# A change to a kernel

A Trainium2 kernel in raw Bass. Each change is traced through the code before it is run; then its result is given, and at the end why.

## The inputs

From the reference program:

~~~python
D_MODEL = 1024
BATCH = 1
SEQ = 1024
DEPTH = 1
CHUNK = 64
D_MIX = D_MODEL
HEAD_DIM = 64
D_A = D_MIX // 2
D_B = D_MIX - D_A
N_HEADS_A = D_A // HEAD_DIM
N_HEADS_B = D_B // HEAD_DIM
N_IDX_HEADS = 16
IDX_DIM = 64
TOPK_MAX = 256
ROPE_THETA = 500000.0
ROT_DIM = HEAD_DIM // 4
IDX_ROT_DIM = IDX_DIM // 4
RET_THETA = 10000.0
Q_BLOCK = 128
N_GROUPS = 4
EXPERTS_PER_GROUP = 8
N_EXPERTS = N_GROUPS * EXPERTS_PER_GROUP
TOP_K_FINE = 2
D_EXPERT = D_MODEL // 2
MOE_BLOCK = 128
EPS = 1e-6
SPLITS = (D_A, D_A, D_A, N_IDX_HEADS * IDX_DIM, IDX_DIM, N_IDX_HEADS, D_B, D_B, D_B, D_B)
D_IN = sum(SPLITS)
kernel_name = 'hybrid_dsa_retention_hmoe_block'
_drawn_inputs = setup_inputs
def setup_inputs(seed: int = 0) -> dict:
    key = jax.random.key(seed)
    ks = jax.random.split(key, 16)
    nrm = jax.random.normal
    D = D_MODEL
    x = nrm(ks[0], (BATCH, SEQ, D), jnp.float32)
    c = nrm(ks[1], (BATCH, D), jnp.float32)
    offs = jax.random.randint(ks[2], (BATCH, 1), 0, 4096)
    positions = (offs + jnp.arange(SEQ)[None, :]).astype(jnp.int32)
    w_ada = nrm(ks[3], (DEPTH, D, 6 * D), jnp.float32) * (0.5 * D ** -0.5)
    b_ada = 0.01 * nrm(ks[4], (DEPTH, 6 * D), jnp.float32)
    g_norm_mix = 1.0 + 0.01 * nrm(ks[5], (DEPTH, D), jnp.float32)
    w_in = nrm(ks[6], (DEPTH, D, D_IN), jnp.float32) * D ** -0.5
    w_o = nrm(ks[7], (DEPTH, D_MIX, D), jnp.float32) * D_MIX ** -0.5
    g_norm_ffn = 1.0 + 0.01 * nrm(ks[8], (DEPTH, D), jnp.float32)
    w_router_group = nrm(ks[9], (DEPTH, D, N_GROUPS), jnp.float32) * D ** -0.5
    w_router_expert = nrm(ks[10], (DEPTH, N_GROUPS, D, EXPERTS_PER_GROUP), jnp.float32) * D ** -0.5
    w_up = nrm(ks[11], (DEPTH, N_EXPERTS, D, D_EXPERT), jnp.float32) * D ** -0.5
    w_gate = nrm(ks[12], (DEPTH, N_EXPERTS, D, D_EXPERT), jnp.float32) * D ** -0.5
    w_down = nrm(ks[13], (DEPTH, N_EXPERTS, D_EXPERT, D), jnp.float32) * D_EXPERT ** -0.5
    g_norm_final = 1.0 + 0.01 * nrm(ks[14], (D,), jnp.float32)
    return {'x': x, 'c': c, 'positions': positions, 'w_ada': w_ada, 'b_ada': b_ada,
            'g_norm_mix': g_norm_mix, 'w_in': w_in, 'w_o': w_o, 'g_norm_ffn': g_norm_ffn,
            'w_router_group': w_router_group, 'w_router_expert': w_router_expert,
            'w_up': w_up, 'w_gate': w_gate, 'w_down': w_down, 'g_norm_final': g_norm_final}
def setup_inputs(seed=0):
    import zlib
    import numpy as np
    out = dict(_drawn_inputs(seed))
    spreads = {}
    factors = {'g_norm_mix': 3.696, 'g_norm_ffn': 3.459, 'g_norm_final': 5.791}
    for name, (base, spread) in spreads.items():
        noise = np.random.default_rng([zlib.crc32(name.encode()), seed]).standard_normal(out[name].shape)
        drawn = base * np.exp(spread * noise) if base else spread * noise
        out[name] = jnp.asarray(drawn.astype(out[name].dtype))
    for name, factor in factors.items():
        out[name] = (out[name] * factor).astype(out[name].dtype)
    return out
~~~

## The kernel

This version passes the check below. Parts that the changes do not touch are left out, as marked.

~~~python
from contextlib import ExitStack
import numpy as np
import concourse.bass as bass
from concourse import mybir
F32 = mybir.dt.float32
F32R = mybir.dt.float32r
I32 = mybir.dt.int32
ALU = mybir.AluOpType
ACT = mybir.ActivationFunctionType
X_AXIS = mybir.AxisListType.X
P = 128
D = 1024
S = 1024
T = S // P
KD = D // P
HD = 64
# ... lines 17 to 21 left out
NE = NG * EPG
FE = 512
KF = FE // P
EPS = 1e-6
D_IN = 4688
MAX_ITEMS = 2 * S // P + NE
HALF = KD * FE // 2
TBL = MAX_ITEMS + 2
# ... lines 30 to 32 left out
B_SPEND = (6.0, 5.0, 6.0)
MIX_SPEND = 5.0
HEADS_SPEND = (2.4, 3.2, 0, 0, 0, 0, 0, 0)
# ... lines 36 to 41 stand in the diff
PI_LO = float(np.float32(TWO_PI - PI_HI - PI_MID))
PI_IN = 3.1415925
CHUNKS_A = (("qi0", 1536, 512), ("qi1", 2048, 512), ("kiwi", 2560, 80), ("qa", 0, 512),
# ... lines 45 to 51 left out
def constant_table():
    p = np.arange(P)
    parts = {}
    parts["ident"] = np.eye(P)
    parts["before"] = (p[:, None] < p[None, :])
    parts["causal"] = (p[None, :] >= p[:, None])
    inv_a = np.float32(500000.0) ** (-np.arange(8, dtype=np.float32) / np.float32(8))
    inv_b = np.float32(10000.0) ** (-np.arange(32, dtype=np.float32) / np.float32(32))
    parts["invf"] = np.tile(np.concatenate([inv_a, inv_b])[None], (P, 1))
    lg = np.log1p(-np.exp2(-5.0 - np.arange(HB)))
    parts["kfac"] = np.exp(-(p[:, None] + 1.0) * lg[None]) * HD ** -0.5
    parts["xi"] = np.exp((p[:, None] + 1.0) * lg[None])
    parts["carry"] = np.tile(np.repeat(np.exp(P * lg), HD)[None], (P, 1))
    parts["unseen"] = np.tile(np.where(p < HD, 1.0, 0.0)[:, None], (1, HD))
# ... lines 66 to 72 stand in the diff
        off += a.shape[1]
    return np.ascontiguousarray(np.concatenate([np.asarray(a, np.float32) for a in parts.values()], 1)), at
CONST, CONST_AT = constant_table()
class Own:
    def __init__(self, engine, step):
        self.engine, self.step, self.count = engine, step, {}
        self.last = None
    def go(self, instruction, sem=None):
        sem = sem or self.step
        instruction.then_inc(sem, 1)
        self.count[sem.name] = self.count.get(sem.name, 0) + 1
        self.last = (sem, self.count[sem.name])
    def wait(self):
        self.engine.wait_ge(*self.last)
    def __call__(self, instruction, sem=None):
        self.go(instruction, sem)
        self.wait()
def block_kernel(nc, x, ccol, pos, w_ada, b_cols, b_gt1, b_sc2, b_sh2, b_gt2, g_cols, g_ffn, g_final, w_in, w_o, w_router,
                 w_up, w_gate, w_down, const, out):
    ctx = ExitStack()
    with ctx:
        def sb(name, shape, dt=F32):
            return ctx.enter_context(nc.sbuf_tensor(name, shape, dt))
        def sem(name):
            return ctx.enter_context(nc.semaphore(name))
        def sems(name, n):
            return [sem(f"{name}{i}") for i in range(n)]
        q_dram = nc.dram_tensor("q_dram", (P, 4, S), F32).ap()
# ... lines 101 to 107 stand in the diff
        BIG = sb_before("BIG", [P, 24576])
        hT = BIG[:, 0:8192].rearrange("p (k s) -> p k s", k=KD)
        ring = [BIG[:, 8192 + 4096 * i:8192 + 4096 * (i + 1)].rearrange("p (k c) -> p k c", k=KD) for i in range(2)]
        qiT = BIG[:, 16384:24576].rearrange("p (j s) -> p j s", j=8)
        ada_slot = [BIG[:, 8192:16384].rearrange("p (k c) -> p k c", k=KD),
                    BIG[:, 16384:24576].rearrange("p (k c) -> p k c", k=KD)]
        ada_late = [BIG[:, a:a + 4096].rearrange("p (k c) -> p k c", k=KD) for a in (0, 4096, 20480)]
        wb = [ring[0], ring[1],
              BIG[:, 16384:20480].rearrange("p (k c) -> p k c", k=KD),
              BIG[:, 20480:24576].rearrange("p (k c) -> p k c", k=KD)]
        wo = BIG[:, 8192:16384].rearrange("p (k c) -> p k c", k=KD)
# ... lines 119 to 125 left out
        raw = sb("raw", [P, 6, HALF])
        whi = sb("whi", [P, 4, HALF], F32R)
        wlo = sb("wlo", [P, 4, HALF], F32R)
        gt2 = sb("gt2", [P, D])[:, :]
        hhi = sb("hhi", [P, KF, P], F32R)
        hlo = sb("hlo", [P, KF, P], F32R)
        sb("spare", [P, 4096])
        xhi = sb("xhi", [P, 2, KD, P], F32R)
        xlo = sb("xlo", [P, 2, KD, P], F32R)
        sb("spare2", [P, ACC_ALL - 4096])
        cst = sb("cst", [P, CONST.shape[1]])
        ones = sb("ones", [P, P])
        WK = sb("WK", [P, 10000])
        late_sum = [BIG[:, a:a + 512] for a in (17408, 17920)] + [WK[:, 512 * m:512 * m + 512] for m in range(4)]
        def c(name):
            a, b = CONST_AT[name]
            return cst[:, a:b]
        ident = c("ident")
        cc = sb("cc", [P, KD])
        bc = sb("bc", [P, 2, KD])
        gc = sb("gc", [P, KD])
        mod = sb("mod", [P, 2, KD])
        posi = sb("posi", [P, T], I32)
# ... lines 149 to 155 stand in the diff
        cosT, sinT, nsinT = tab[:, 0], tab[:, 1], tab[:, 2]
        def work(spec):
            out_, off = {}, 0
            for name, shape in spec:
                n = int(np.prod(shape))
                v = WK[:, off:off + n]
                if len(shape) == 2:
                    v = v.rearrange("p (a b) -> p a b", a=shape[0])
                elif len(shape) == 3:
                    v = v.rearrange("p (a b c) -> p a b c", a=shape[0], b=shape[1])
                out_[name] = v
                off += n
            assert off <= 10000, off
            return out_
        W0 = work([("sq", (D,)), ("mac", (2, D)), ("dg", (512,)), ("ang", (T, 40)), ("k", (T, 40)), ("r", (T, 40)), ("c", (T, 40))])
        WA = work([("tmp", (3, 512)), ("s1", (128,)), ("s2", (128,)), ("trq", (2, 512)), ("R", (3, 1024))])
        WB = work([("qA", (2, 512)), ("kA", (2, 512)), ("qB", (512,)), ("kB", (512,)), ("v", (2, 512)),
                   ("g", (2, 512)), ("qBD", (4, 2, P)), ("kT", (4, P)), ("st", (4, P)),
                   ("y", (2, 512)), ("sq", (512,))])
        WB["S"] = KV[:, 8192:9216].rearrange("p (h n) -> p h n", h=HB)
        Wk = KV[:, 9216:10240]
        m8 = sb("m8", [P, 8])[:, :]
        WC = work([("sums", (4, 512)), ("S", (3, 1024)), ("PT", (2, 512)),
                   ("y", (512,)), ("yb", (512,)), ("yT", (8, P)), ("bias01", (256,)), ("wr", (8 * 36,)),
                   ("sq", (D,))])
# ... lines 181 to 186 left out
        WC["h2T"] = WC["yT"]
        WR = work([("e1", (T, NE)), ("e2", (T, NE)), ("A", (T, NE)), ("pre", (T, NE)), ("V", (T, NE)),
                   ("tmp", (T, NE)), ("f", (T, 8)), ("f2", (T, 8)), ("o1", (T, 8)), ("o2", (T, 8)),
# ... lines 190 to 209 stand in the diff
        f_ms = [small[:, 55 + s:56 + s] for s in range(2)]
        f_rs = [small[:, 57 + s:58 + s] for s in range(2)]
        PS = ctx.enter_context(nc.psum_tensor("PS", [P, 8, 512], F32))
# ... lines 213 to 219 left out
        G = Signals()
# ... lines 221 to 232 left out
        LATE = (("gt1", 2), ("sc2", 4), ("sh2", 3), ("gt2", 5))
        LATE_SLOT = (0, 1, 2, 0, 2, 0, 2, 0)
# ... lines 235 to 237 left out
        def tile(t):
            return slice(P * t, P * (t + 1))
# ... lines 240 to 268 left out
        TAIL = 2
        GATE, DOWN, UP = (0, 1), (2, 3), (4, 5)
        def place(i, s, q):
            if s == TAIL:
                return 6 * i + (q - 4), q
            if isinstance(i, int) and i == 0:
                return (q, q) if q in GATE else (q - 2, q - 2)
            return 6 * i + (q - 2), (2 + 6 * s + q) % 4
        def known(i, below):
            return isinstance(i, int) and i < below
        PEELED = 3
        MOST_ROUNDS = (MAX_ITEMS - PEELED - 1) // 2
# ... lines 281 to 287 left out
        def count(rounds):
            return 2 * rounds + PEELED + 1
        block = ctx.enter_context(nc.Block())
        @block.sync
        def _(sp):
# ... lines 293 to 295 left out
            for t in range(T):
                sp.dma_start(xall[:, t, :], x_v[t]).then_inc(G(f"ld_x{t}"), 16)
            for s, part in enumerate((1, 0)):
                for h in range(2):
                    sp.dma_start(ada_slot[s][:, 4 * h:4 * h + 4], wada_v[:, part, 4 * h:4 * h + 4])\
                        .then_inc(G(f"slot{2 * s + h}"), 16)
# ... lines 302 to 336 left out
            for i in range(T):
# ... lines 338 to 340 left out
                if i >= 1:
                    sp.wait_ge(G("c_ytr"), i)
                sp.dma_start(WC["yb"], yb_dram[tile(i), :]).then_inc(G("ld_yb"), 16)
                if i >= 1:
                    sp.wait_ge(G("c_x1"), i)
                    sp.dma_start(x1_dram[tile(i - 1), :], WC["x"]).then_inc(G("st_x1"), 16)
# ... lines 347 to 350 left out
                    sp.dma_start(xn_dram[tile(i - 1), :], WC["sq"]).then_inc(G("st_xn"), 16)
                    sp.wait_ge(G("st_x1"), 16 * i)
# ... lines 353 to 358 left out
            sp.dma_start(gt2, b_gt2).then_inc(G("ld_gt2"), 16)
            sp.wait_ge(G("c_x1"), T)
            sp.dma_start(x1_dram[tile(T - 1), :], WC["x"]).then_inc(G("st_x1"), 16)
            sp.wait_ge(G("c_xn"), T)
            sp.dma_start(xn_dram[tile(T - 1), :], WC["sq"]).then_inc(G("st_xn"), 16)
            sp.wait_ge(G("st_x1"), 16 * T)
            sp.wait_ge(G("r_items"), 1)
            sp.wait_ge(G("b7_ready"), len(uses7))
            rounds = nc.sync.value_load(items[0:1, 63:64], min_val=1, max_val=MOST_ROUNDS)
            def half(item, i, s, q):
                expert = nc.sync.value_load(items[0:1, item:item + 1] if isinstance(item, int) else
                                            items[0:1, bass.ds(item, 1)], min_val=0, max_val=NE - 1)
                src = (wg_v, wd_v, wu_v)[q // 2][bass.ds(expert, 1)].squeeze(0)
                h = q % 2
                if q in DOWN:
# ... lines 374 to 376 left out
                if not known(i, 1) and not (known(i, 2) and q in DOWN):
                    sp.wait_ge(G("m_lo"), place(i - 1, 0, q)[0] + 1)
                sp.dma_start(dst, src).then_inc(G(f"ld_e{q}"), 16)
            def step(i, s, last):
                for q in GATE:
                    half(i, i, s, q)
                if not known(i, 1):
                    for q in DOWN:
                        half(i - 1, i, s, q)
                for q in UP:
                    half(i, i, s, q)
# ... lines 388 to 416 stand in the diff
            own(tt(small[:, 8:16], small[:, 0:8], expo[:, :], ALU.pow), G("pool_rstd"))
            for t in range(T):
# ... lines 419 to 425 left out
            def b_root(t):
                pool.wait_ge(G("b_ms"), t + 1)
                own(tt(small[:, 40:48], small[:, 32:40], expo[:, :], ALU.pow), G("b_rs"))
            for t in range(T):
# ... lines 430 to 435 left out
                own(tt(k3, k3, c("kfac").unsqueeze(2).to_broadcast([P, HB, HD]), ALU.mult), G("b_kr"))
                if t >= 1:
                    b_root(t - 1)
            def load_late(m):
                n, h = divmod(m, 2)
                slot = LATE_SLOT[m]
                if slot in LATE_SLOT[:m]:
                    pool.wait_ge(G("late_sum"), max(k for k in range(m) if LATE_SLOT[k] == slot) + 1)
                pool.dma_start(ada_late[slot], wada_v[:, LATE[n][1], :, 512 * h:512 * h + 512])\
                    .then_inc(G(f"ld_late{slot}"), 16)
# ... lines 446 to 453 left out
            for kind, n in order:
                for m in {("late", 0): (3, 4), ("mix", 0): (5,), ("late", 1): (6,), ("late", 2): (7,)}.get((kind, n), ()):
                    load_late(m)
# ... lines 457 to 475 stand in the diff
                    if not known(i, 1):
                        pool.wait_ge(G("m_xtr"), i)
# ... lines 478 to 503 stand in the diff
            own = Own(act, G("act_step"))
            A = nc.scalar.activation
            for t in range(T):
                act.wait_ge(G(f"ld_x{t}"), 16)
                own(A(W0["sq"], xall[:, t, :], ACT.Square, accum_out=small[:, 16 + t:17 + t]), G("act_sq"))
# ... lines 509 to 511 left out
            own.go(A(flat(sinT), flat(W0["r"]), ACT.Sin))
            own.go(A(flat(nsinT), flat(W0["r"]), ACT.Sin, scale=-1.0))
            own(A(flat(cosT), flat(W0["c"]), ACT.Sin), G("rope_tab"))
            for t in range(T):
                act.wait_ge(G("xt_ready"), t + 1)
# ... lines 517 to 529 stand in the diff
                act.wait_ge(G("a_proj"), u + 1)
                if name == "va":
# ... lines 532 to 536 left out
                        act.wait_ge(G("a_tr"), m - 2)
                    dst = WA["tmp"][:, m % 3, 0:w]
# ... lines 539 to 546 stand in the diff
                act.wait_ge(G("sc_ready"), u + 1)
                if u >= 3:
                    act.wait_ge(G("sc_acc"), u - 2)
                own.go(A(WA["R"][:, u % 3, 0:K], PS[:, b:b + 2, :].rearrange("p b c -> p (b c)")[:, 0:K], ACT.Relu),
# ... lines 551 to 553 left out
            def b_evacuate(t):
# ... lines 555 to 558 left out
                own.go(A(WB["qBD"][0:64, :, 0, :], pq[0:64], ACT.Copy))
                own.go(A(WB["qBD"][64:128, :, 1, :], pq[64:128], ACT.Copy), G("b_qbd"))
                act.wait_ge(G("b_trk"), t + 1)
                own.go(A(WB["kT"], PS[:, 5, :].rearrange("p (j n) -> p j n", j=4), ACT.Copy), G("b_kT"))
            act.wait_ge(G("sc_acc"), NU)
            for t in range(T):
# ... lines 565 to 568 left out
                own.go(A(WB["v"][:, t % 2], PS[:, 2, :], ACT.Copy), G("b_v"))
                act.wait_ge(G("b_proj"), 4 * t + 4)
                own.go(A(WB["g"][:, t % 2], PS[:, 3, :], ACT.Silu), G("b_g"))
# ... lines 572 to 575 left out
            for kind, i in order:
                if kind == "heads":
                    i, lo, hi = i
                    K = cols_of(i)
                    for h in range(lo, hi + 1):
                        u = HA * i + h
                        if h < hi:
                            act.wait_ge(G("c_soft"), u + 1)
                            S_ = WC["S"][:, u % 3, 0:K]
                            own.go(A(S_, S_, ACT.Exp, bias=nmax[:, u % 4:u % 4 + 1], scale=-1.0,
                                     accum_out=ssum[:, i % 2, h:h + 1]), G("c_exp"))
                        if h > lo:
                            for g in range(groups(i)):
# ... lines 589 to 593 left out
                                own.go(A(WC["PT"][:, n % 2, 0:w], PS[:, 4 + n % 2, 0:w], ACT.Copy), G("c_pt"))
                if kind == "mix":
                    act.wait_ge(G("c_ytr"), i + 1)
                    own.go(A(WC["yT"], PS[:, 4:6, :].rearrange("p b (k n) -> p (b k) n", k=4), ACT.Copy), G("c_yT"))
                if kind == "norm":
# ... lines 599 to 602 left out
                    own.go(A(WC["sq"], WC["x"], ACT.Square, accum_out=small[:, 52:53]), G("c_sq"))
                if kind == "route":
                    act.wait_ge(G("c_htr"), i + 1)
                    own.go(A(WC["h2T"], PS[:, 4:6, :].rearrange("p b (k n) -> p (b k) n", k=4), ACT.Copy), G("c_h2"))
            act.wait_ge(G("r_arg"), 1)
            own.go(A(flat(WR["cg"]), flat(WR["cg"]), ACT.Exp))
            own(A(WR["e2x"], WR["e2x"], ACT.Exp), G("r_exp"))
            act.wait_ge(G("r_done"), 1)
            rounds = nc.scalar.value_load(items[0:1, 63:64], min_val=1, max_val=MOST_ROUNDS)
            def high(i, s, q):
                n, slot = place(i, s, q)
                act.wait_ge(G(f"ld_e{q}"), 16 * i + 16 if q not in DOWN else 16 * i)
                if not (isinstance(n, int) and n < 4):
                    act.wait_ge(G("m_used"), n - 3)
                nc.scalar.activation(whi[:, slot], raw[:, q], ACT.Copy).then_inc(G("m_hi"), 1)
            def high_rows(i, s):
# ... lines 619 to 633 stand in the diff
                    .then_inc(G("m_hhi"), 1)
            def step(i, s, last):
                if not known(i, 1):
                    high_hidden(i - 1)
                high(i, s, UP[0])
                act.wait_ge(G("m_used"), place(i, s, GATE[1])[0] + 1)
                if not known(i, 1):
                    act.wait_ge(G("m_h"), i)
                nc.scalar.activation(WM["hs"], PS[:, 2, :], ACT.Silu).then_inc(G("m_silu"), 1)
                high(i, s, UP[1])
# ... lines 644 to 655 stand in the diff
            for q in GATE:
# ... lines 657 to 678 stand in the diff
            V = nc.vector
            def own_columns(bank, scratch, at, h, signal):
                s3 = scratch.rearrange("p (k n) -> p k n", k=4)
                own(V.tensor_tensor(s3, PS[:, bank, :].rearrange("p (k n) -> p k n", k=4),
                                    ident.unsqueeze(1).to_broadcast([P, 4, P]), ALU.mult), signal)
# ... lines 684 to 688 left out
            own(V.tensor_tensor(W0["ang"], posf[:, :].unsqueeze(2).to_broadcast([P, T, 40]),
                                c("invf").unsqueeze(1).to_broadcast([P, T, 40]), ALU.mult))
# ... lines 691 to 700 left out
            own(V.tensor_scalar(small[:, 0:8], small[:, 16:24], 1.0 / D, EPS, ALU.mult, ALU.add), G("dve_ms"))
            dve.wait_ge(G("pool_rstd"), 1)
            for t in range(T):
                own.go(V.tensor_scalar(xall[:, t, :], xall[:, t, :], small[:, 8 + t:9 + t], None, ALU.mult),
                       G("xn_ready"))
            for n in range(2 * KD):
                s, k = divmod(n, KD)
                mac = W0["mac"][:, s]
                if n % 4 == 0:
                    dve.wait_ge(G(f"slot{n // 4}"), 16)
# ... lines 711 to 779 left out
            own.wait()
# ... lines 781 to 806 left out
            def late_sums(parts):
                for m in parts:
                    slot = LATE_SLOT[m]
                    w_, total = ada_late[slot], late_sum[m % 6]
                    dve.wait_ge(G(f"ld_late{slot}"), 16 * LATE_SLOT[:m + 1].count(slot))
# ... lines 812 to 843 left out
            own.wait()
# ... lines 845 to 868 left out
                    own.go(V.tensor_tensor(WB["S"][:, 4 * half:4 * half + 4],
                                           PS[:, 6 + half, :].rearrange("p (h n) -> p h n", h=4),
                                           c("causal").unsqueeze(1).to_broadcast([P, 4, P]), ALU.mult),
                           G("b_sm") if half else None)
# ... lines 873 to 913 left out
            def negated_logits(u):
# ... lines 915 to 922 left out
                own.go(V.tensor_tensor_reduce(
                    out=WC["S"][:, u % 3, 0:K], in0=PS[:, b:b + 2, :].rearrange("p b c -> p (b c)")[:, 0:K],
                    in1=bias, scale=-HD ** -0.5, scalar=3.0e38, op0=ALU.add, op1=ALU.min,
                    accum_out=nmax[:, u % 4:u % 4 + 1]), G("c_soft"))
            negated_logits(0)
            negated_logits(1)
            for kind, i in order:
# ... lines 930 to 939 left out
                if kind == "late":
                    row = LATE[i][0]
# ... lines 942 to 953 left out
                if kind == "rows":
# ... lines 955 to 957 left out
                    if i >= 1:
                        dve.wait_ge(G("c_ytr"), i)
# ... lines 960 to 972 left out
                        own(V.tensor_tensor(WC["sq"][:, part], PS[:, 7, :], WC["gt1"][:, part], ALU.mult),
                            G("b7_free"))
# ... lines 975 to 981 left out
                    own(V.scalar_tensor_tensor(WC["sq"], WC["x"], small[:, 49:50], WC["sc2"], ALU.mult, ALU.mult))
                    own(V.tensor_tensor(WC["sq"], WC["sq"], WC["sh2"], ALU.add), G("c_xn"))
# ... lines 984 to 986 left out
            dve.wait_ge(G("st_x1"), 16 * T)
# ... lines 988 to 1014 left out
            for e, o in (("e1", "o1"), ("e2", "o2")):
                own(V.tensor_tensor(WR[e].rearrange("p t (g e) -> p t g e", g=NG),
                                    WR["G"].unsqueeze(3).to_broadcast([P, T, NG, EPG]),
                                    WR[o].unsqueeze(2).to_broadcast([P, T, NG, EPG]), ALU.mult))
            own(V.tensor_tensor(WR["A"], WR["e1"], WR["e2"], ALU.add))
            own(V.memset(WR["pre"][:, 0], 0.0))
            for t in range(1, T):
                own(V.tensor_tensor(WR["pre"][:, t], WR["pre"][:, t - 1], WR["A"][:, t - 1], ALU.add))
            own(V.tensor_tensor(WR["cnt"], WR["pre"][:, T - 1], WR["A"][:, T - 1], ALU.add), G("r_dve"))
# ... lines 1024 to 1028 left out
            for k in range(1, T):
                own(V.scalar_tensor_tensor(nb, WR["cnt"], float(P * k), nb, ALU.is_gt, ALU.add))
            own(V.tensor_copy(ends[:, 0], nb))
            for n, step in enumerate((1, 2, 4, 8, 16)):
# ... lines 1033 to 1036 left out
            it2 = WR["it"][0:1, 0:MAX_ITEMS * NE].rearrange("p (i e) -> p i e", i=MAX_ITEMS)
            own(V.tensor_tensor(it2, end[0:1].unsqueeze(1).to_broadcast([1, MAX_ITEMS, NE]),
                                c("iota")[0:1, 0:MAX_ITEMS].unsqueeze(2).to_broadcast([1, MAX_ITEMS, NE]),
                                ALU.is_le))
            own(V.tensor_reduce(WR["ef"][0:1, 0:MAX_ITEMS], it2, X_AXIS, ALU.add))
            own(V.tensor_scalar(WR["ef"][0:1, 0:MAX_ITEMS], WR["ef"][0:1, 0:MAX_ITEMS], float(NE - 1), None,
                                ALU.min))
            own(V.tensor_scalar(WR["h"][0:1, 0:MAX_ITEMS // 2], c("even")[0:1, :], end[0:1, NE - 1:NE], None,
                                ALU.is_lt))
            own(V.tensor_reduce(WR["h"][0:1, 32:33], WR["h"][0:1, 0:MAX_ITEMS // 2], X_AXIS, ALU.add))
            own(V.tensor_scalar(WR["h"][0:1, 32:33], WR["h"][0:1, 32:33], (PEELED + 1) / 2, None, ALU.subtract))
            own(V.tensor_copy(items[0:1, 0:MAX_ITEMS], WR["ef"][0:1, 0:MAX_ITEMS]))
            own(V.tensor_copy(items[0:1, 63:64], WR["h"][0:1, 32:33]), G("r_items"))
            own(V.tensor_tensor(WR["start"], end, nb, ALU.subtract))
            own(V.scalar_tensor_tensor(WR["V"], WR["start"].unsqueeze(1).to_broadcast([P, T, NE]), float(P), rank,
                                       ALU.mult, ALU.add))
# ... lines 1053 to 1059 stand in the diff
            it3 = WR["it"][:, 0:768].rearrange("p (r k) -> p r k", r=16)
            own(V.tensor_scalar(WR["h48"], c("iota")[:, 1:49], float(P), None, ALU.mult))
            own(V.tensor_tensor(it3, row16.unsqueeze(2).to_broadcast([P, 16, 48]),
# ... lines 1063 to 1078 stand in the diff
                dve.wait_ge(G("m_hi"), n + 1)
                V.tensor_tensor(wlo[:, slot], raw[:, q], whi[:, slot].bitcast(F32), ALU.subtract)\
                    .then_inc(G("m_lo"), 1)
            def low_rows(i, s):
                dve.wait_ge(G("m_xhi"), i + 1)
                V.tensor_tensor(xlo[:, s], PS[:, 0:2, :].rearrange("p b (k n) -> p (b k) n", k=4),
                                xhi[:, s].bitcast(F32), ALU.subtract).then_inc(G("m_xlo"), 1)
            def low_hidden(i):
# ... lines 1087 to 1096 stand in the diff
                low(i, s, UP[0])
                low(i, s, UP[1])
                if not last:
# ... lines 1100 to 1111 stand in the diff
            for q in GATE:
# ... lines 1113 to 1138 stand in the diff
            mm, tr = nc.tensor.matmul, nc.tensor.transpose
            def turn_rows(rows, bank):
                for k in range(KD):
                    last = tr(PS[:, bank + k // 4, P * (k % 4):P * (k % 4) + P], rows[:, P * k:P * k + P], ident)
# ... lines 1143 to 1150 left out
            for s in range(2):
                pe.wait_ge(G("mac_done"), s + 1)
                for h in range(2):
                    last = mm(PS[:, 2 * s + h, :], ones[:, :], W0["mac"][:, s, 512 * h:512 * h + 512], start=True,
# ... lines 1155 to 1281 left out
            for kind, i in order:
# ... lines 1283 to 1304 left out
                if kind == "late":
                    for h in range(2):
                        pe.wait_ge(G("late_sum"), 2 * i + h + 1)
                        bank7(("late", i, h))
                        mm(PS[:, 7, :], ones[:, :], late_sum[(2 * i + h) % 6], start=True, stop=True)\
                            .then_inc(G("b7_ready"), 1)
                if kind == "mix":
# ... lines 1312 to 1317 left out
                    last.then_inc(G("c_ytr"), 1)
                    pe.wait_ge(G("c_yT"), i + 1)
                    pe.wait_ge(G("ld_wo"), 16)
                    for h in range(2):
                        bank7(("mix", i, h))
                        for k in range(KD):
                            last = mm(PS[:, 7, :], WC["yT"][:, k, :], wo[:, k, 512 * h:512 * h + 512], start=(k == 0),
                                      stop=(k == KD - 1))
                        last.then_inc(G("b7_ready"), 1)
                if kind == "route":
                    pe.wait_ge(G("c_xn"), i + 1)
                    turn_rows(WC["sq"], 4).then_inc(G("c_htr"), 1)
# ... lines 1330 to 1332 left out
                    for k in range(KD):
                        last = mm(PS[:, 7, 0:36], WC["h2T"][:, k, :], WC["wr"][:, 36 * k:36 * k + 36],
                                  start=(k == 0), stop=(k == KD - 1))
                    last.then_inc(G("b7_ready"), 1)
            pe.wait_ge(G("r_dve"), 1)
            rank = PS[:, 0, 0:256]
            mm(rank, c("before"), WR["A"].rearrange("p t e -> p (t e)"), start=True, stop=False)
# ... lines 1340 to 1348 stand in the diff
                pe.wait_ge(G(f"ld_rows{s}"), 8 * (i - s) + 16)
                if not known(i, 1):
                    pe.wait_ge(G("m_xlo"), i)
                spread = WM["Xg"][:, s].rearrange("p (n k) -> p k n", k=KD)
                for k in range(KD):
                    last = tr(PS[:, k // 4, P * (k % 4):P * (k % 4) + P], spread[:, k], ident)
                last.then_inc(G("m_xtr"), 1)
            def split_product(out_, x_hi, x_lo, w_hi, w_lo, first, final):
                mm(out_, x_hi, w_hi, start=first, stop=False)
                mm(out_, x_hi, w_lo, start=False, stop=False)
                return mm(out_, x_lo, w_hi, start=False, stop=final)
            def rows_half(i, s, q, bank):
                n, slot = place(i, s, q)
                pe.wait_ge(G("m_lo"), n + 1)
                h = q % 2
                for k in range(4):
                    part = slice(512 * k, 512 * k + 512)
                    last = split_product(PS[:, bank, :], xhi[:, s, 4 * h + k], xlo[:, s, 4 * h + k],
                                         whi[:, slot, part], wlo[:, slot, part], h == 0 and k == 0, h == 1 and k == 3)
                last.then_inc(G("m_used"), 1)
            def turn_hidden(i):
                pe.wait_ge(G("m_h"), i + 1)
                spread = WM["h"].rearrange("p (n k) -> p k n", k=KF)
                for k in range(KF):
                    last = tr(PS[:, 4, P * k:P * k + P], spread[:, k], ident)
                last.then_inc(G("m_htr"), 1)
# ... lines 1375 to 1381 stand in the diff
                    pe.wait_ge(G("m_lo"), n + 1)
                    for h in range(2):
                        for k in range(2):
                            part = slice(1024 * k + 512 * h, 1024 * k + 512 * h + 512)
                            kk = 2 * (q % 2) + k
                            last = split_product(PS[:, 5 + h, :], hhi[:, kk], hlo[:, kk], whi[:, slot, part],
                                                 wlo[:, slot, part], kk == 0, kk == KF - 1)
                    last.then_inc(G("m_used"), 1)
            def step(i, s, last):
                pe.wait_ge(G("m_xlo"), i + 1)
                if not known(i, 1):
                    pe.wait_ge(G("m_silu"), i)
                rows_half(i, s, GATE[0], 2)
                if not known(i, 1):
# ... lines 1396 to 1399 left out
                if not known(i, 1):
                    down(i, s)
                    pe.wait_ge(G("m_h"), i)
# ... lines 1403 to 1405 left out
            steps(pe, rounds, step)
            turn_hidden(count(rounds) - 1)
            down(count(rounds), TAIL)
_OUT = "out_dram"
def kernel(**inputs):
    import concourse.bacc as _bacc
    from concourse.bass_utils import run_bass_kernel_spmd as _run
    a = {k: np.asarray(v) for k, v in inputs.items()}
    def cols(v):
        return v.reshape(KD, P).T
    b = a["b_ada"][0].reshape(6, D)
# ... lines 1417 to 1448 left out
~~~

## The check

Each version is built for the chip and then run in the instruction-level simulator with its race detector on. The run must end, and the outputs must be finite and agree with the reference within bounds. A version can fail by a data race, a semaphore race, a deadlock, NaN or inf, wrong values, a read of memory that it has not written, or a refusal by the build. The simulator fills memory that was never written with NaN and refuses most reads of bytes that still belong to an earlier tile.

## Change 1, to the kernel above

~~~diff
--- before.py
+++ after.py
@@ -36,6 +36,7 @@
 TAKEN = -3.4e38
 NEG_LOGIT = -1.0e30
 ROUND = 12582912.0
+NO_TOKEN = 4096
 TWO_PI = 2.0 * np.pi
 PI_HI = 6.28125
 PI_MID = float(np.float32(np.round((TWO_PI - PI_HI) * 2**20) / 2**20))
@@ -66,7 +67,7 @@
     parts["desc"] = np.tile(np.arange(8, 0, -1)[None], (P, 1))
     parts["iota"] = np.tile(np.arange(P)[None], (P, 1))
     parts["even"] = np.tile(2 * np.arange(MAX_ITEMS // 2)[None], (P, 1))
-    parts["token"] = p[:, None] + P * np.arange(T)[None]
+    parts["token"] = p[:, None] + P * np.arange(T)[None] - NO_TOKEN
     at, off = {}, 0
     for name, a in parts.items():
         at[name] = (off, off + a.shape[1])
@@ -101,7 +102,6 @@
         yb_dram = nc.dram_tensor("yb_dram", (S, DMIX), F32).ap()
         x1_dram = nc.dram_tensor("x1_dram", (S, D), F32).ap()
         xn_dram = nc.dram_tensor("xn_dram", (S, D), F32).ap()
-        y_dram = nc.dram_tensor("y_dram", (MAX_ITEMS * P, D), F32).ap()
         before = ExitStack()
         def sb_before(name, shape):
             return before.enter_context(nc.sbuf_tensor(name, shape, F32))
@@ -149,7 +149,6 @@
         posf = sb("posf", [P, T])
         tab = sb("tab", [P, 3, T, 40])
         wsc = sb("wsc", [P, T, NIH])
-        zero = sb("zero", [P, 512])
         small = sb("small", [P, 64])
         expo = sb("expo", [P, 8])
         L = sb("L", [P, T, 36])
@@ -190,20 +189,19 @@
                    ("ca", (T, 8)), ("G", (T, NG)), ("cg", (T, NG)), ("m", (T,)), ("gm", (T,)), ("t1", (T,)),
                    ("t2", (T,)), ("e2x", (T,)), ("cnt", (NE,)), ("nb", (NE,)), ("ends", (2, NE)), ("start", (NE,)),
                    ("row", (2, T)), ("q", (2, T)), ("r", (2, T)), ("h48", (48,)), ("it", (MAX_ITEMS * NE,)),
-                   ("ohp", (2, P)), ("ohi", (2, 64)), ("ef", (64,)), ("h", (64,))])
-        WM = work([("Xg", (2, D)), ("xT", (KD, P)), ("h", (FE,)), ("hs", (FE,)), ("Y", (2, D))])
-        NF = 4
+                   ("ef", (64,)), ("h", (64,))])
+        WR["ohp"] = WK[:, 6312:6312 + 16 * P].rearrange("p (r n) -> p r n", r=16)
+        WR["ohi"] = WK[:, 8360:8360 + 16 * 2 * TBL].rearrange("p (r a n) -> p r a n", r=16, a=2)
+        WM = work([("h", (FE,)), ("hs", (FE,)), ("gap", (1192,)), ("Y", (2, D)), ("Xg", (2, D))])
         raw_all = raw[:, :, :].rearrange("p q c -> p (q c)")
-        WF = {name: [raw_all[:, D * (NF * n + s):D * (NF * n + s + 1)] for s in range(NF)]
-              for n, name in enumerate(("y1", "y2"))}
-        WF["sq"] = raw_all[:, 8 * D:9 * D]
-        WF["x"] = [WK[:, 6144 + D * s:6144 + D * (s + 1)] for s in range(2)] + \
-            [raw_all[:, D * s:D * (s + 1)] for s in (9, 10)]
-        WF["gf"] = WK[:, 8192:8192 + D]
+        WF = {"x": [raw_all[:, D * t:D * t + D] for t in range(T)], "sq": raw_all[:, 8 * D:9 * D],
+              "gf": WK[:, 8360:8360 + D]}
         sw = sb("sw", [P, 2, T])
-        srow = sb("srow", [P, 2, T], I32)
         tbl = sb("tbl", [P, TBL], I32)
-        gidx = sb("gidx", [P, 2 * NF], I32)
+        gidx = sb("gidx", [P, 2], I32)
+        sidx = sb("sidx", [P, 2], I32)
+        tw = sb("tw", [P, TBL])
+        wcol = sb("wcol", [P, 2])
         ssum = sb("ssum", [P, 2, 8])
         nmax = sb("nmax", [P, 4])
         items = sb("items", [1, 64], I32)
@@ -388,29 +386,22 @@
                 if known(i, 1):
                     sp.wait_ge(G("r_done"), 1)
                     sp.dma_start(WF["gf"], g_final).then_inc(G("ld_gf"), 16)
-                    for t in range(2):
-                        sp.dma_start(WF["x"][t], x1_dram[tile(t), :]).then_inc(G(f"ld_x{t}"), 16)
             steps(sp, rounds, step)
             for q in DOWN:
                 half(count(rounds) - 1, count(rounds), TAIL, q)
             sp.wait_ge(G("m_end"), 1)
-            for t in range(2, NF):
+            for t in range(T):
                 sp.dma_start(WF["x"][t], x1_dram[tile(t), :]).then_inc(G(f"ld_x{t}"), 16)
             for t in range(T):
                 sp.wait_ge(G("f_out"), t + 1)
-                sp.dma_start(out[tile(t), :], WF["x"][t % NF]).then_inc(G(f"slot{t % NF}"), 16)
-                n = t - 1 + NF
-                if NF <= n < T:
-                    sp.wait_ge(G(f"slot{n % NF}"), 16 + 16 * (n // NF))
-                    sp.dma_start(WF["x"][n % NF], x1_dram[tile(n), :]).then_inc(G(f"ld_x{n}"), 16)
-            for s in range(NF):
-                sp.wait_ge(G(f"slot{s}"), 16 + 16 * (T // NF))
+                sp.dma_start(out[tile(t), :], WF["x"][t]).then_inc(G(f"slot{t % 4}"), 16)
+            for s in range(4):
+                sp.wait_ge(G(f"slot{s}"), 16 + 16 * (T // 4))
         @block.gpsimd
         def _(pool):
             own = Own(pool, G("pool_step"))
             tt = nc.gpsimd.tensor_tensor
             own.go(nc.gpsimd.memset(expo[:, :], -0.5))
-            own(nc.gpsimd.memset(zero[:, :], 0.0), G("pool_zeros"))
             own(nc.gpsimd.memset(ones[:, :], 1.0), G("pool_ones"))
             own(nc.gpsimd.memset(KV[:, 8192:10240], 0.0), G("pool_zero"))
             pool.wait_ge(G("dve_ms"), 1)
@@ -457,19 +448,35 @@
                 if kind == "norm":
                     pool.wait_ge(G("c_ms"), n + 1)
                     own(tt(small[:, 49:50], small[:, 48:49], expo[:, 0:1], ALU.pow), G("c_rs"))
+            pool.wait_ge(G("c_ytr"), T)
+            own(nc.gpsimd.memset(WM["Xg"], 0.0), G("xg_clear"))
             pool.wait_ge(G("r_done"), 1)
             pool.wait_ge(G("st_xn"), 16 * T)
+            pool.wait_ge(G("st_x1"), 16 * T)
             rounds = nc.gpsimd.value_load(items[0:1, 63:64], min_val=1, max_val=MOST_ROUNDS)
             def take_index(column, s):
                 nc.gpsimd.tensor_copy(gidx[:, s:s + 1], column).then_inc(G("m_idx"), 1)
             def gather(s):
                 nc.gpsimd.indirect_dma_start(
                     out=WM["Xg"][:, s], out_offset=None, in_=xn_dram,
-                    in_offset=bass.IndirectOffsetOnAxis(ap=gidx[:, s:s + 1], axis=0)).then_inc(G(f"ld_rows{s}"), 16)
+                    in_offset=bass.IndirectOffsetOnAxis(ap=gidx[:, s:s + 1], axis=0),
+                    bounds_check=S - 1, oob_is_err=False).then_inc(G(f"ld_rows{s}"), 16)
+            def add_rows(s):
+                nc.gpsimd.indirect_dma_start(
+                    out=x1_dram, out_offset=bass.IndirectOffsetOnAxis(ap=sidx[:, s:s + 1], axis=0),
+                    in_=WM["Y"][:, s], in_offset=None, bounds_check=S - 1, oob_is_err=False,
+                    compute_op=ALU.add).then_inc(G(f"st_y{s}"), 16)
+            def column(table, i):
+                return table[:, i:i + 1] if known(i, PEELED + 1) else table[:, bass.ds(i, 1)]
+            def take_place(i, s):
+                nc.gpsimd.tensor_copy(sidx[:, s:s + 1], column(tbl, i)).then_inc(G("m_place"), 1)
+            def take_weight(i, s):
+                nc.gpsimd.tensor_copy(wcol[:, s:s + 1], column(tw, i)).then_inc(G("m_w"), 1)
             for i in range(2):
                 take_index(tbl[:, i:i + 1], i)
             pool.wait_ge(G("m_idx"), 2)
             gather(0)
+            take_weight(0, 0)
             def step(i, s, last):
                 if not last:
                     pool.wait_ge(G("m_idx"), i + 2)
@@ -478,26 +485,27 @@
                     pool.wait_ge(G(f"ld_rows{s}"), 8 * (i - s) + 16)
                     take_index(tbl[:, i + 2:i + 3] if known(i, PEELED) else tbl[:, bass.ds(i + 2, 1)], s)
                     gather(1 - s)
+                if not known(i, 1):
+                    pool.wait_ge(G("m_place"), i)
+                    if not known(i, 2):
+                        pool.wait_ge(G(f"st_y{s}"), 8 * (i - s))
+                    pool.wait_ge(G("m_yd"), i)
+                take_place(i, s)
+                if not last:
+                    take_weight(i + 1, 1 - s)
+                if not known(i, 1):
+                    add_rows(1 - s)
             steps(pool, rounds, step)
+            pool.wait_ge(G("st_y0"), 8 * count(rounds))
+            pool.wait_ge(G("m_yd"), count(rounds))
+            pool.wait_ge(G("m_place"), count(rounds))
+            take_weight(count(rounds) - 1, 1)
+            add_rows(1)
             pool.wait_ge(G("m_end"), 1)
             def f_root(t):
                 pool.wait_ge(G("f_ms"), t + 1)
                 own(tt(f_rs[t % 2], f_ms[t % 2], expo[:, 0:1], ALU.pow), G("f_rs"))
-            def gather_pair(t):
-                s = t % NF
-                if t >= NF:
-                    pool.wait_ge(G("f_sum"), t - NF + 1)
-                for e, name in enumerate(("y1", "y2")):
-                    column = gidx[:, 2 * s + e:2 * s + e + 1]
-                    own(nc.gpsimd.tensor_copy(column, srow[:, e, t:t + 1]))
-                    nc.gpsimd.indirect_dma_start(
-                        out=WF[name][s], out_offset=None, in_=y_dram,
-                        in_offset=bass.IndirectOffsetOnAxis(ap=column, axis=0)).then_inc(G(f"f_y{s}"), 16)
-            for t in range(NF - 1):
-                gather_pair(t)
-            for t in range(T):
-                if t + NF - 1 < T:
-                    gather_pair(t + NF - 1)
+            for t in range(T):
                 f_root(t)
         @block.scalar
         def _(act):
@@ -517,13 +525,6 @@
                 b = 4 + 2 * (t % 2)
                 own.go(A(hT[:, :, tile(t)], PS[:, b:b + 2, :].rearrange("p b (k n) -> p (b k) n", k=4), ACT.Copy),
                        G("hT_raw"))
-            act.wait_ge(G("pool_zeros"), 1)
-            def zero_rows(n):
-                n, h = divmod(n, 2)
-                rows = slice(n * MAX_ITEMS // 4 * P, (n + 1) * MAX_ITEMS // 4 * P)
-                act.dma_start(y_dram[rows, 512 * h:512 * h + 512].rearrange("(i p) c -> p i c", p=P),
-                              zero[:, :].unsqueeze(1).to_broadcast([P, MAX_ITEMS // 4, 512]))\
-                    .then_inc(G(f"st_y{h}"), 16)
             def a_copy(u):
                 name, _, w = CHUNKS_A[u // T]
                 t = u % T
@@ -539,8 +540,6 @@
                 own.go(A(dst, PS[:, u % 4, 0:w], ACT.Copy), G("a_copied"))
             for u in range(NA1 * T):
                 a_copy(u)
-                if T <= u < T + 8:
-                    zero_rows(u - T)
             for u in range(NU):
                 K = cols_of(FIRST_SCORED + u // NIH)
                 b = 2 * (u % 3)
@@ -619,15 +618,6 @@
                 act.wait_ge(G("m_xtr"), i + 1)
                 nc.scalar.activation(xhi[:, s], PS[:, 0:2, :].rearrange("p b (k n) -> p (b k) n", k=4), ACT.Copy)\
                     .then_inc(G("m_xhi"), 1)
-            def down_half(i, s, after):
-                act.wait_ge(G("m_used"), after + 1)
-                act.wait_ge(G(f"st_y{s}"), 8 * (i - s) + 64)
-                nc.scalar.activation(WM["Y"][:, s, 0:512], PS[:, 5, :], ACT.Copy).then_inc(G("m_ya"), 1)
-            def store(i, s):
-                act.wait_ge(G("m_ya"), i + 1)
-                act.wait_ge(G("m_yd"), i + 1)
-                rows = slice(i * P, (i + 1) * P) if known(i, PEELED) else bass.ds(i * P, P)
-                act.dma_start(y_dram[rows, :], WM["Y"][:, s]).then_inc(G(f"st_y{s}"), 16)
             def high_hidden(i):
                 act.wait_ge(G("m_htr"), i + 1)
                 nc.scalar.activation(hhi[:, :, :], PS[:, 4, :].rearrange("p (k n) -> p k n", k=KF), ACT.Copy)\
@@ -644,12 +634,8 @@
                 if not last:
                     high_rows(i + 1, 1 - s)
                     high(i + 1, 1 - s, GATE[0])
-                if not known(i, 1):
-                    down_half(i - 1, 1 - s, place(i, s, DOWN[1])[0])
                 if not last:
                     high(i + 1, 1 - s, GATE[1])
-                if not known(i, 1):
-                    store(i - 1, 1 - s)
                 for q in DOWN:
                     high(i + 1, TAIL if last else 1 - s, q)
             high_rows(0, 0)
@@ -657,22 +643,13 @@
                 high(0, 0, q)
             steps(act, rounds, step)
             high_hidden(count(rounds) - 1)
-            down_half(count(rounds) - 1, 1, place(count(rounds), TAIL, DOWN[1])[0])
-            store(count(rounds) - 1, 1)
-            act.wait_ge(G("m_idx"), count(rounds) + 1)
-            act.wait_ge(G("st_y0"), 8 * count(rounds) + 64)
-            act.wait_ge(G("st_y1"), 8 * count(rounds) + 64)
+            act.wait_ge(G("m_hlo"), count(rounds))
+            act.wait_ge(G("st_y0"), 8 * count(rounds))
+            act.wait_ge(G("st_y1"), 8 * count(rounds))
             own(A(small[:, 62:63], expo[:, 0:1], ACT.Copy), G("m_end"))
-            def f_scale(t):
-                act.wait_ge(G(f"f_y{t % NF}"), 32 * (t // NF + 1))
-                y1 = WF["y1"][t % NF]
-                own(A(y1, y1, ACT.Copy, scale=sw[:, 0, t:t + 1]), G("f_scaled"))
-            f_scale(0)
-            for t in range(T):
-                if t < T - 1:
-                    f_scale(t + 1)
-                act.wait_ge(G("f_sum"), t + 1)
-                own(A(WF["sq"], WF["x"][t % NF], ACT.Square, accum_out=small[:, 53 + t % 2:54 + t % 2]), G("f_sq"))
+            for t in range(T):
+                act.wait_ge(G(f"ld_x{t}"), 32)
+                own(A(WF["sq"], WF["x"][t], ACT.Square, accum_out=small[:, 16 + t:17 + t]), G("f_sq"))
         @block.vector
         def _(dve):
             own = Own(dve, G("dve_step"))
@@ -1053,7 +1030,6 @@
             for e, name in enumerate(("e1", "e2")):
                 own(V.tensor_tensor(WR["tmp"], WR[name], WR["V"], ALU.mult))
                 own(V.tensor_reduce(WR["row"][:, e], WR["tmp"], X_AXIS, ALU.add))
-                own(V.tensor_copy(srow[:, e, :], WR["row"][:, e]))
             row16 = WR["row"].rearrange("p e t -> p (e t)")
             q16 = WR["q"].rearrange("p e t -> p (e t)")
             r16 = WR["r"].rearrange("p e t -> p (e t)")
@@ -1063,16 +1039,25 @@
                                 WR["h48"].unsqueeze(1).to_broadcast([P, 16, 48]), ALU.is_ge))
             own(V.tensor_reduce(q16, it3, X_AXIS, ALU.add))
             own(V.scalar_tensor_tensor(r16, q16, -float(P), row16, ALU.mult, ALU.add))
-            for n in range(2 * T):
-                e, t = divmod(n, T)
-                if n >= 2:
-                    dve.wait_ge(G("r_acc"), n - 1)
-                own.go(V.tensor_scalar(WR["ohp"][:, n % 2], c("iota"), WR["r"][:, e, t:t + 1], None, ALU.is_equal))
-                own.go(V.tensor_scalar(WR["ohi"][:, n % 2], c("iota")[:, 0:64], WR["q"][:, e, t:t + 1],
-                                       c("token")[:, t:t + 1], ALU.is_equal, ALU.mult), G("r_oh"))
+            ohp, ohi = WR["ohp"], WR["ohi"]
+            own.go(V.tensor_tensor(ohi[:, :, 1], c("iota")[:, 0:TBL].unsqueeze(1).to_broadcast([P, 16, TBL]),
+                                   q16.unsqueeze(2).to_broadcast([P, 16, TBL]), ALU.is_equal))
             own.wait()
-            dve.wait_ge(G("r_acc"), 2 * T)
-            own(V.tensor_copy(tbl[:, :], PS[:, 2, 0:TBL]), G("r_done"))
+            for e in range(2):
+                own.go(V.tensor_tensor(ohi[:, 8 * e:8 * e + 8, 0], ohi[:, 8 * e:8 * e + 8, 1],
+                                       c("token").unsqueeze(2).to_broadcast([P, T, TBL]), ALU.mult))
+            own.go(V.tensor_tensor(ohp[:, 0:8], c("iota").unsqueeze(1).to_broadcast([P, 8, P]),
+                                   r16[:, 0:8].unsqueeze(2).to_broadcast([P, 8, P]), ALU.is_equal))
+            own.wait()
+            for e in range(2):
+                own.go(V.tensor_tensor(ohi[:, 8 * e:8 * e + 8, 1], ohi[:, 8 * e:8 * e + 8, 1],
+                                       sw[:, e, :].unsqueeze(2).to_broadcast([P, T, TBL]), ALU.mult),
+                       G("r_oh") if e == 0 else None)
+            own.go(V.tensor_tensor(ohp[:, 8:16], c("iota").unsqueeze(1).to_broadcast([P, 8, P]),
+                                   r16[:, 8:16].unsqueeze(2).to_broadcast([P, 8, P]), ALU.is_equal), G("r_oh"))
+            dve.wait_ge(G("r_acc"), 1)
+            own(V.tensor_copy(tw[:, :], PS[:, 2, TBL:2 * TBL]))
+            own(V.tensor_scalar(tbl[:, :], PS[:, 2, 0:TBL], float(NO_TOKEN), None, ALU.add), G("r_done"))
             rounds = nc.vector.value_load(items[0:1, 63:64], min_val=1, max_val=MOST_ROUNDS)
             def low(i, s, q):
                 n, slot = place(i, s, q)
@@ -1087,10 +1072,12 @@
                 dve.wait_ge(G("m_hhi"), i + 1)
                 V.tensor_tensor(hlo[:, :, :], PS[:, 4, :].rearrange("p (k n) -> p k n", k=KF),
                                 hhi[:, :, :].bitcast(F32), ALU.subtract).then_inc(G("m_hlo"), 1)
-            def down_half(i, s, after):
+            def down_rows(i, s, after):
                 dve.wait_ge(G("m_used"), after + 1)
-                dve.wait_ge(G(f"st_y{s}"), 8 * (i - s) + 64)
-                V.tensor_copy(WM["Y"][:, s, 512:1024], PS[:, 6, :]).then_inc(G("m_yd"), 1)
+                if not known(i, 2):
+                    dve.wait_ge(G(f"st_y{s}"), 8 * (i - s))
+                V.tensor_tensor(WM["Y"][:, s], PS[:, 5:7, :].rearrange("p b c -> p (b c)"), gt2, ALU.mult)\
+                    .then_inc(G("m_yd"), 1)
             def step(i, s, last):
                 if not known(i, 1):
                     low_hidden(i - 1)
@@ -1100,12 +1087,14 @@
                     low(i + 1, 1 - s, GATE[0])
                     low_rows(i + 1, 1 - s)
                 if not known(i, 1):
-                    down_half(i - 1, 1 - s, place(i, s, DOWN[1])[0])
+                    down_rows(i - 1, 1 - s, place(i, s, DOWN[1])[0])
                 if not last:
                     low(i + 1, 1 - s, GATE[1])
                 dve.wait_ge(G("m_silu"), i + 1)
                 dve.wait_ge(G("m_used"), place(i, s, UP[1])[0] + 1)
-                V.tensor_tensor(WM["h"], WM["hs"], PS[:, 3, :], ALU.mult).then_inc(G("m_h"), 1)
+                dve.wait_ge(G("m_w"), i + 1)
+                V.scalar_tensor_tensor(WM["h"], WM["hs"], wcol[:, s:s + 1], PS[:, 3, :], ALU.mult, ALU.mult)\
+                    .then_inc(G("m_h"), 1)
                 for q in DOWN:
                     low(i + 1, TAIL if last else 1 - s, q)
             low_rows(0, 0)
@@ -1113,26 +1102,19 @@
                 low(0, 0, q)
             steps(dve, rounds, step)
             low_hidden(count(rounds) - 1)
-            down_half(count(rounds) - 1, 1, place(count(rounds), TAIL, DOWN[1])[0])
+            down_rows(count(rounds) - 1, 1, place(count(rounds), TAIL, DOWN[1])[0])
             dve.wait_ge(G("m_end"), 1)
             dve.wait_ge(G("ld_gf"), 16)
             def f_finish(t):
-                xf = WF["x"][t % NF]
+                xf = WF["x"][t]
                 dve.wait_ge(G("f_rs"), t + 1)
                 own(V.scalar_tensor_tensor(xf, xf, f_rs[t % 2], WF["gf"], ALU.mult, ALU.mult), G("f_out"))
             for t in range(T):
                 s = t % 2
-                xf, y1, y2 = WF["x"][t % NF], WF["y1"][t % NF], WF["y2"][t % NF]
-                dve.wait_ge(G(f"f_y{t % NF}"), 32 * (t // NF + 1))
-                dve.wait_ge(G("f_scaled"), t + 1)
-                own(V.scalar_tensor_tensor(y1, y2, sw[:, 1, t:t + 1], y1, ALU.mult, ALU.add))
-                own(V.tensor_tensor(y1, y1, gt2, ALU.mult))
-                dve.wait_ge(G(f"ld_x{t}"), 32)
-                own(V.tensor_tensor(xf, xf, y1, ALU.add), G("f_sum"))
+                dve.wait_ge(G("f_sq"), t + 1)
+                own(V.tensor_scalar(f_ms[s], small[:, 16 + t:17 + t], 1.0 / D, EPS, ALU.mult, ALU.add), G("f_ms"))
                 if t >= 1:
                     f_finish(t - 1)
-                dve.wait_ge(G("f_sq"), t + 1)
-                own(V.tensor_scalar(f_ms[s], small[:, 53 + s:54 + s], 1.0 / D, EPS, ALU.mult, ALU.add), G("f_ms"))
             f_finish(T - 1)
         @block.tensor
         def _(pe):
@@ -1340,9 +1322,11 @@
             mm(rank, ones[:, :], WR["pre"].rearrange("p t e -> p (t e)"), start=False, stop=True)
             mm(PS[:, 1, 0:NE], ones[:, :], WR["cnt"], start=True, stop=True).then_inc(G("r_pe"), 1)
             for n in range(2 * T):
-                pe.wait_ge(G("r_oh"), n + 1)
-                mm(PS[:, 2, 0:64], WR["ohp"][:, n % 2], WR["ohi"][:, n % 2], start=(n == 0),
-                   stop=(n == 2 * T - 1)).then_inc(G("r_acc"), 1)
+                if n % T == 0:
+                    pe.wait_ge(G("r_oh"), n // T + 1)
+                last = mm(PS[:, 2, 0:2 * TBL], WR["ohp"][:, n], WR["ohi"][:, n].rearrange("p a n -> p (a n)"),
+                          start=(n == 0), stop=(n == 2 * T - 1))
+            last.then_inc(G("r_acc"), 1)
             pe.wait_ge(G("r_done"), 1)
             rounds = nc.tensor.value_load(items[0:1, 63:64], min_val=1, max_val=MOST_ROUNDS)
             def turn(i, s):
@@ -1375,7 +1359,6 @@
             def down(i, s):
                 pe.wait_ge(G("m_hlo"), i)
                 if not known(i, 2):
-                    pe.wait_ge(G("m_ya"), i - 1)
                     pe.wait_ge(G("m_yd"), i - 1)
                 for q in DOWN:
                     n, slot = place(i, s, q)
~~~

### Trace

1. Hunks in order.
- Constants: `NO_TOKEN = 4096`; "token" becomes token − 4096.
- DRAM and SBUF: `y_dram` and `zero` go. `ohp`, `ohi`, `WM` and `WF` are laid out anew in WK and raw. `sidx`, `tw`, `wcol` are new; `gidx` shrinks; `srow` goes.
- SP: all eight x1 loads now stand right after `m_end`; the out stores use `slot{t % 4}`.
- Pool: clears `Xg`, gathers with a bounds check, copies place and weight, and adds rows into `x1_dram`. The final gathers go.
- ACT: zero rows, `down_half`, `store` and `f_scale` go.
- DVE: one-hots are built in bulk, `tw` and `tbl` come from bank 2, `down_rows` scales by `gt2`, and `h` is scaled by `wcol`.
- PE: 16 matmuls into `PS[:, 2, 0:2 * TBL]` with two `r_oh` waits; `m_ya` goes.

2. WK offsets. MAX_ITEMS is 48 and TBL is 50. WR through `o2` is 1792. The small fields reach 2216, `it` ends at 3752, `ef` at 3816, `h` at 3880. The new WM has h 0–512, hs 512–1024, gap to 2216, Y 2216–4264, Xg 4264–6312. `ohp` is 6312–8360. `ohi` is 8360 + 1600 = 9960, inside 10000. `gf` is 8360–9384. None of the live tables overlap. SBUF shrinks: `zero` frees 2048 bytes, and the additions are a few hundred.

3. May Pool clear Xg after only `c_ytr` T? In WC, 4264–6312 holds S slot 2 (4096–5120), PT (5120–6144) and the head of y. The c_ytr increment sits on PE's last transpose of y and yb. PE's reads of S and PT come before it, and the DVE and ACT writers of those were waited for by PE. WR's work list stays below 3880 and `ohp` and `ohi` start at 6312, so DVE may build them meanwhile. Lines 181 to 186, which bind `WC["x"]` and others, are left out, so an alias there cannot be checked.

4. Does DVE write `ohi` over a live `WC["sq"]`? By the work list sq is 8736–9760, and the last `st_xn` DMA reads it. The printed DVE wait is `st_x1` at 16*T; SP issues the last xn store without waiting on it. Issue order is not completion order: by the Trainium skill's DMA page, completion is not FIFO per issuing engine. The lines after the wait, 988 to 1014, are left out. There is evidence, though: the passing kernel loaded `gf` into 8192–9216, over the same sq, after SP had waited on `r_done`, which DVE posts, but not on st_xn. DVE most likely waits for st_xn before r_done, though that load does not show it. Whether that wait precedes the new writes is not printed. This stays open as the main risk.

5. Other old bytes under `ohp`/`ohi`: y, yb and yT/h2T were read by PE before or in the last route product, whose bank 7 result DVE consumes. `wr` likewise; bias01 is read by DVE alone.

6. One-hots. Plane 1 is written, then `own.wait()`; plane 0 is plane 1 times token; ohp[0:8] is written, then a wait; plane 1 is multiplied in place by `sw`. The first r_oh sits on the e = 0 multiply, with ohp[0:8] already complete. The second sits on ohp[8:16], after the e = 1 multiply. VectorE is strict FIFO, and this kernel signals such pairs elsewhere by the last one. PE waits for 1 at n = 0 and 2 at n = 8. `row16` order is (e t), so n = 8e + t matches `sw[:, e]` and token t. `sw` was used only at the end before; its writer is in left-out lines, and the printed DVE code up to here holds none, so it lies earlier.

7. Bank 2: 100 fp32 columns, start at n = 0 only, stop at n = 15. Each (row, item) has at most one token, so the sum is token − 4096 or 0, and adding 4096 gives the token or 4096. The integers are exact. tw gets the weight or 0. `tbl` carries r_done after tw has been waited on.

8. An empty row has index 4096 > 1023, so its gather is skipped. Is Xg then unwritten? `memset(WM["Xg"], 0.0)` precedes both slots; later rows hold old finite xn. Their weight is 0, so h and Y are 0, and the add is skipped too. Within one item all tokens belong to one expert, so real indices are unique.

9. Do adds of different items collide on one token? Step 1: `m_place` ≥ 1, `m_yd` ≥ 1, add item 0. Step 2: `st_y0` ≥ 16, so item 0 has landed, then add item 1. Step 3: `st_y1` ≥ 8(3 − 1) = 16, item 1 landed, then add item 2. Count is 2·rounds + 4, even; the tail waits `st_y0` ≥ 8·count, all even items, then adds count − 1. Every accumulate waits for its predecessor, which meets the warning on accumulating DMAs. `st_x1` 16*T orders the first against the base rows.

10. Reuse of sidx, wcol and Y. sidx[s] is rewritten after the add of item i − 2 has completed. wcol[1−s] is rewritten after `m_yd` ≥ i; DVE did h(i − 1) before that. The extra tail `take_weight(count − 1, 1)` repeats the same value after m_yd = count. Y[s] for item 2 waits `st_y0` ≥ 16. m_w reaches i + 1 with item i's weight, as DVE requires.

11. Deadlock? DVE at item i needs the weight taken in Pool step i − 1, which needs m_yd ≥ i − 1, from DVE step i − 1 before its own h. Pool issues gather i + 1 before blocking on m_yd. Of m_yd, PE's down needs only i − 1. No cycle closes.

12. ACT lost `down_half`'s own wait on DOWN's `m_used`. Can `high_hidden` overwrite hhi early? It waits `m_htr`; PE's turn_hidden for item i − 1 follows the previous step's down, and matmuls complete in order. PE's `m_hlo` wait covers DVE's read. Banks 5 and 6 are now read only by DVE, after m_used, and rewritten after m_yd.

13. Operands. `down_rows` has one PSUM input and gt2. The `scalar_tensor_tensor` has hs in SBUF, an SBUF scalar and one PSUM input. gt2 was used at the end with no ld_gt2 wait removed here, so its completion lies in the left-out late rows on DVE, before the rounds.

14. Tail. ACT waits for both st_y totals, then `m_end`. SP then loads x1 into raw 0–8192, with sq at 8192–9216 of 12288. The last add follows DVE's last raw read. ld_x reaches 32; slots reach 16 + 32 = 48. f_ms and f_rs alternate, each rewrite after `f_finish` of t − 2.

15. Values: w·down(h) equals down(w·h), gt2 distributes over the sum, and x1 supplies the residual. Agreement is expected.

16. Nothing certain was found. The riskiest new access is the serial read-modify-write on `x1_dram`, closed by `pool.wait_ge(G(f"st_y{s}"), 8 * (i - s))`. The chief doubt is ohi over sq while the last xn store reads it, a possible data race. The forecast is a pass.

Verdict before the run: it passes the check (chance of passing: 72 in 100).

### Result

The version passed the check. It also gave the right result on a Trainium2 chip.

## Why change 1 passed

A near version failed with a data race:

~~~text
RaceCondition: Single-core race (core 0)
WRITE(small) without proper synchronization with prior op READ(small) which is DVE instruction #1631, but this WRITE is only synchronized with DVE instructions through #1630.
Prior Instruction I-5507 : DVE TensorScalarPtr wait:S[f_sq]>=1 out=[dt.float32@small_set+55:[[64, 128], [1, 1]]] in=[dt.float32@small_set+53:[[64, 128], [1, 1]], 0.0009765625, 0.000001] op0=AluOpType.mult reverse0=False op1=AluOpType.add reverse1=False apply_transpose=False is_tensor_scalar_addr=False is_scalar_tensor_tensor=False is_tensor_tensor_scan=False negate_second_output=False  update:S[f_ms]++1
[cut]
~~~

From that version to this one:

~~~diff
--- before.py
+++ after.py
@@ -491,12 +491,14 @@
                         pool.wait_ge(G(f"st_y{s}"), 8 * (i - s))
                     pool.wait_ge(G("m_yd"), i)
-                    add_rows(1 - s)
                 take_place(i, s)
                 if not last:
                     take_weight(i + 1, 1 - s)
+                if not known(i, 1):
+                    add_rows(1 - s)
             steps(pool, rounds, step)
-            pool.wait_ge(G("m_place"), count(rounds))
             pool.wait_ge(G("st_y0"), 8 * count(rounds))
             pool.wait_ge(G("m_yd"), count(rounds))
+            pool.wait_ge(G("m_place"), count(rounds))
+            take_weight(count(rounds) - 1, 1)
             add_rows(1)
             pool.wait_ge(G("m_end"), 1)
@@ -648,5 +650,5 @@
             for t in range(T):
                 act.wait_ge(G(f"ld_x{t}"), 32)
-                own(A(WF["sq"], WF["x"][t], ACT.Square, accum_out=small[:, 53 + t % 2:54 + t % 2]), G("f_sq"))
+                own(A(WF["sq"], WF["x"][t], ACT.Square, accum_out=small[:, 16 + t:17 + t]), G("f_sq"))
         @block.vector
         def _(dve):
@@ -1111,5 +1113,5 @@
                 s = t % 2
                 dve.wait_ge(G("f_sq"), t + 1)
-                own(V.tensor_scalar(f_ms[s], small[:, 53 + s:54 + s], 1.0 / D, EPS, ALU.mult, ALU.add), G("f_ms"))
+                own(V.tensor_scalar(f_ms[s], small[:, 16 + t:17 + t], 1.0 / D, EPS, ALU.mult, ALU.add), G("f_ms"))
                 if t >= 1:
                     f_finish(t - 1)
~~~

The weak place is the statistic that ACT hands to DVE in the final norm. The change removes `act.wait_ge(G("f_sum"), t + 1)`, so ACT's squares now wait only for `ld_x{t}` and ACT's own completion. Nothing holds ACT back behind DVE.

The near version kept two columns, `small[:, 53 + t % 2:54 + t % 2]`. Its message names the prior read: DVE I-5507, waiting `f_sq` >= 1, reads column 53 and writes column 55, so it is t = 0. The message as printed does not name the WRITE; in the printed code the next writer of column 53 is ACT's square for t = 2. It is ordered with DVE only through #1630, and the read is #1631.

The passing kernel used the same two columns safely. There, `f_sum` for t = 2 came after DVE's `f_ms` for t = 1, hence after the read for t = 0.

This version writes and reads `small[:, 16 + t:17 + t]`: eight columns for T = 8, none reused within the loop. ACT may run ahead freely. The printed early reader of columns 16 to 23 is the DVE instruction that posts `dve_ms` when it completes, long before the final norm. The code and message decide the case: for ACT and DVE here, a reused column needs a wait that covers its last reader, and separate columns need none within the loop.

The other hunk of the near diff reorders Pool work and adds the tail's `take_weight(count(rounds) - 1, 1)`; the message does not bear on it.

The trace in hindsight. The forecast was right. The decisive place was missed: step 14 covers `f_ms` and `f_rs` but never the accumulator column that ACT writes and DVE reads, nor the loss of ACT's `f_sum` wait. Step 16 ranks the adds into `x1_dram` first; the recounted waits in step 9 (16, 16, then 8 times the count) do hold, yet the near version broke elsewhere. The simulator reported no race for step 4's doubt over `WC["sq"]` and the last xn store; the ordering line itself is left out. Steps 3, 4, 6, 12 and 13 rest partly on left-out lines (aliases, the st_xn wait, the writer of `sw`, PE's order, the gt2 wait); step 4's "most likely" is a guess.

To carry over. When a change removes a consumer-to-producer wait from a loop, list every small slot the producer rewrites, accumulator outputs included, and check that each has its own column or a remaining wait on its last reader.
